# A change to a kernel

A Trainium2 kernel in Tile. Each change is traced through the code before it is run; then its result is given, and at the end why.

## The inputs

From the reference program:

~~~python
D_MODEL = 1024
BATCH = 1
SEQ = 128
DEPTH = 2
DEC_BATCH = 1
DEC_SEQ = 512
PAST_LEN = 128
GRID_W = 64
EPS = 1e-6
CHUNK = 64
SHORT_CONV = 3
N_EVEN = (DEPTH + 1) // 2
N_ODD = DEPTH // 2
HY_W = D_MODEL // 2
HY_ORDER = 2
HY_EMB = 33
HY_BANDS = (HY_EMB - 1) // 2
HY_FILTER_HIDDEN = 64
HY_TARGET = 1e-2
HY_FAST = 0.3
HY_SLOW = 1.5
M_HEADS = 4
M_DH = (D_MODEL // 2) // M_HEADS
M_W = M_HEADS * M_DH
EV_CONV = 3 * HY_W + 2 * M_W
EV_PROJ = EV_CONV + 2 * M_W + 4 * M_HEADS
EV_OUT_IN = HY_W + M_W
SSD_INNER = 2 * D_MODEL
SSD_HEADDIM = 64
SSD_HEADS = SSD_INNER // SSD_HEADDIM
SSD_GROUPS = 8
SSD_HPG = SSD_HEADS // SSD_GROUPS
SSD_STATE = 128
SSD_CONV_DIM = SSD_INNER + 2 * SSD_GROUPS * SSD_STATE
OD_PROJ = SSD_INNER + SSD_CONV_DIM + 2 * SSD_HEADS
FFN_HIDDEN = -(-8 * D_MODEL // (3 * 256)) * 256
kernel_name = "hybrid_hyena_mlstm_ssd_prefix_diffusion_step"
~~~

The reference program's inputs, by name, type and shape:

~~~text
x_prompt: float32 [1, 128, 1024]
x_sample: float32 [1, 512, 1024]
state_mlstm_C: float32 [1, 1, 2, 4, 128, 128]
state_mlstm_n: float32 [1, 1, 2, 4, 128]
state_mlstm_m: float32 [1, 1, 2, 4]
state_ssd: float32 [1, 1, 2, 32, 64, 128]
c: float32 [1, 1024]
c_ctx: float32 [1024]
mod_w: float32 [2, 1024, 6144]
mod_b: float32 [2, 6144]
norm1_g: float32 [2, 1024]
norm2_g: float32 [2, 1024]
ffn_w1: float32 [2, 1024, 2816]
ffn_w3: float32 [2, 1024, 2816]
ffn_w2: float32 [2, 2816, 1024]
final_g: float32 [1024]
ev_in_w: float32 [1, 1024, 3600]
ev_conv_w: float32 [1, 3, 2560]
ev_conv_b: float32 [1, 2560]
hy_w1: float32 [1, 33, 64]
hy_b1: float32 [1, 64]
hy_w2: float32 [1, 64, 64]
hy_b2: float32 [1, 64]
hy_w3: float32 [1, 64, 2048]
hy_freq: float32 [1, 64]
hy_bias: float32 [1, 2, 512]
m_gate_b: float32 [1, 16]
m_norm_g: float32 [1, 512]
ev_out_w: float32 [1, 1024, 1024]
od_in_w: float32 [1, 1024, 6208]
od_conv_w: float32 [1, 3, 4096]
od_conv_b: float32 [1, 4096]
ssd_dt_bias: float32 [1, 2, 32]
ssd_A_log: float32 [1, 2, 32]
ssd_D: float32 [1, 32]
ssd_norm_g: float32 [1, 2048]
od_out_w: float32 [1, 2048, 1024]
~~~

## The kernel

This version passes the check below. Parts that the changes do not touch are left out, as marked.

~~~python
import numpy as np
import concourse.bass as bass
import concourse.tile as tile
from concourse import mybir
F32 = mybir.dt.float32
F32R = mybir.dt.float32r
BF16 = mybir.dt.bfloat16
AF = mybir.ActivationFunctionType
ALU = mybir.AluOpType
T = 640
NC = 128
TA = 384
SEGS = ((0, 128), (128, 384), (384, 640))
GRP = ((0, 384), (384, 640))
CLS = ((0, 128, 0), (128, 640, 1))
LAG = 3
HT = 1
HS = "f00 f01 e4 i00 i01 f10 f11 e4 i10 i11"
HM = (0, 1, 2)
MP = 0
NPL = 12
PD = "md"
PI = "md"
SC = lambda d, s: d < 4
NA=5
PAIRS = (0, 4, 1, 5, 2, 6, 3, 7)
CHUNKS = ((0, 6), (6, 12), (12, 17), (17, 22))
def weight_tiles(w):
    k, m = w.shape[0] // 128, w.shape[1] // 128
    return w.reshape(k, 128, m, 128).transpose(2, 0, 1, 3)
def units(tiles):
    t = tiles.reshape(-1, 8, 128, 128)
    return np.ascontiguousarray(t.transpose(0, 2, 1, 3))
def cols(v):
    return np.ascontiguousarray(v.reshape(-1, 128).T)
def layout(P):
    P = {k: np.asarray(v) for k, v in P.items()}
    A = {}
    x = np.concatenate([P["x_prompt"][0], P["x_sample"][0]], 0)
    A["x"] = np.ascontiguousarray(x.T.reshape(8, 128, T).transpose(1, 0, 2))
    cond = np.zeros((128, 8, 32), np.float32)
    cond[:, :, 0] = cols(P["c_ctx"])
    cond[:, :, 1] = cols(P["c"][0])
    A["cond"] = cond
    A["modw"] = np.ascontiguousarray(P["mod_w"].reshape(2, 8, 128, 6, 1024).transpose(0, 3, 1, 2, 4))
    A["modb"] = np.ascontiguousarray(
        np.repeat(P["mod_b"].reshape(2, 6, 8, 128).transpose(3, 0, 1, 2)[..., None], 2, -1))
    g = np.stack([P["norm1_g"][0], P["norm2_g"][0], P["norm1_g"][1], P["norm2_g"][1], P["final_g"]])
    A["ng"] = np.ascontiguousarray(np.repeat(g.reshape(5, 8, 128).transpose(2, 0, 1)[..., None], 2, -1))
    w13, w2 = [], []
    for l in range(2):
        a = np.stack([weight_tiles(P["ffn_w1"][l]), weight_tiles(P["ffn_w3"][l])], 1)
        w13.append(a.reshape(22, 2, 2, 4, 128, 128).transpose(0, 2, 4, 1, 3, 5).reshape(22, 2, 128, 1024))
        b = weight_tiles(P["ffn_w2"][l])
        w2.append(units(np.concatenate([b[:, s:e].reshape(-1, 128, 128) for s, e in CHUNKS])))
    A["w13"] = np.ascontiguousarray(np.stack(w13))
    A["w2"] = np.stack(w2)
    A["ident"] = np.eye(128, dtype=np.float32)
    even_layout(P, A)
    odd_layout(P, A)
    return A
def parts(x64):
    x = x64.astype(np.float32)
    b = x.view(np.uint32).astype(np.uint64)
    b = (b + 0x7FF + ((b >> 12) & 1)) & 0xFFFFF000
    hi = b.astype(np.uint32).view(np.float32).reshape(x.shape)
    return hi, (x64 - hi).astype(np.float32)
# ... lines 68 to 87 left out
def hy_feats(L, idx):
    f = np.float32
    t = np.linspace(0.0, 1.0, L, dtype=f)
    ang = f(2.0 * np.pi / L) * np.arange(L, dtype=f)[:, None] * np.linspace(1e-4, 15, 16, dtype=f)[None]
    feats = np.concatenate([t[:, None], np.cos(ang), -np.sin(ang)], -1).astype(f)
    feats = np.concatenate([feats, np.zeros((1, 33), f)], 0)
    t = np.concatenate([t, np.zeros(1, f)])
    return feats[idx].T, t[idx]
EV_ORDER = [0, 1, 4, 5, 8, 9, 2, 3, 6, 7, 10, 11]
def even_layout(P, A):
# ... lines 98 to 101 left out
    gb = np.zeros((128, 1), np.float32)
    for q, c in enumerate((0, 8, 4, 12)):
        wg[:, 32 * q:32 * q + 4] = w[:, 3584 + c:3588 + c]
        gb[32 * q:32 * q + 4, 0] = P["m_gate_b"][0][c:c + 4]
# ... lines 106 to 164 left out
    z, xs, B, C = (weight_tiles(w[:, a:b]) for a, b in ((0, 2048), (2048, 4096), (4096, 5120), (5120, 6144)))
# ... lines 166 to 202 left out
class Kern:
    def __init__(self, tc, I, O, dbg=None):
        self.tc, self.nc, self.I, self.O, self.dbg = tc, tc.nc, I, O, dbg
    def dump(self, name, tile_ap, idx=None):
        if self.dbg is not None and name in self.dbg:
            o = self.O[name]
            self.nc.gpsimd.dma_start(o if idx is None else o[idx], tile_ap)
    def build(self):
        tc = self.tc
        with tc.tile_pool(name="const", bufs=1) as cp, \
             tc.tile_pool(name="w", bufs=1) as wp, \
             tc.tile_pool(name="hbuf", bufs=1) as hp, \
             tc.tile_pool(name="tmp", bufs=1) as tp, \
             tc.tile_pool(name="dram", bufs=1, space=bass.MemoryType.DRAM) as dp:
# ... lines 217 to 219 left out
            rp = tc.tile_pool(name="root", bufs=1, side="right", reuse_waits="tile")
            self.rp = rp.__enter__()
            with self.psum("f", mm=3, aux=3, md=2):
# ... lines 223 to 225 left out
                self.xp.__exit__(None, None, None)
    def psum(self, name, **bufs):
        self.psb = bufs
        return self.PsumPhase(self, name)
    class PsumPhase:
        def __init__(self, k, name):
            self.k, self.pool = k, k.tc.tile_pool(name="ps" + name, bufs=1, space=bass.MemoryType.PSUM,
                                                  reuse_waits="tile")
        def __enter__(self):
            self.k.pp = self.pool.__enter__()
        def __exit__(self, *a):
            return self.pool.__exit__(*a)
    def tick(self, n=1):
        for _ in range(n):
            while self.bg:
                try:
                    next(self.bg[0])
                    break
                except StopIteration:
                    self.bg.pop(0)
    def settle(self):
        while self.bg and self.open:
            self.tick()
    def even(self):
        nc, tc, I = self.nc, self.tc, self.I
        right = dict(bufs=1, side="right", reuse_waits="tile")
        with tc.tile_pool(name="qkv", **right) as vp:
            with self.psum("s", mm=3, aux=2, nr=2, md=1), \
                 tc.tile_pool(name="mat", bufs=1, reuse_waits="tile") as matp, \
                 tc.tile_pool(name="filt", **right) as fp:
# ... lines 256 to 268 left out
            with self.psum("m", mm=3, aux=4, md=1):
                with tc.tile_pool(name="ml", **right) as mp:
# ... lines 271 to 278 left out
        with self.psum("h", fw=4, iv=3, md=1), tc.tile_pool(name="mat", bufs=1, reuse_waits="tile") as matp, \
             tc.tile_pool(name="hy", **right) as yp:
# ... lines 281 to 283 left out
            for c in range(4):
                z = yp.tile([128, 641], F32, name=f"z{c}")
# ... lines 286 to 308 left out
    def y_tiles(self, ds):
        for d in ds:
            self.yH.append(self.hb("H", d))
            self.yL.append(self.hb("L", d))
    def hyena_in(self, p, get):
        self.cvd = self.dp.tile([12, 128, 641], F32, name="cvd")
        for b, ct in enumerate(EV_ORDER):
            y = self.t(p, (128, 641), "stage", 2)
            self.conv(self.block(get, (13 + b) * 8, self.hH, self.hL), y, self.evcw[:, ct])
            self.nc.sync.dma_start(self.cvd[ct], y)
    def ev_out(self, part, ds, tag="mm"):
        i = 4 * part
        for d in ds:
            j = 32 + 4 * PAIRS.index(d) if part else 4 * d
            p = self.block(self.get, j, self.yH[i:i + 4], self.yL[i:i + 4], tag)
            self.residual(d, p, self.modA[0, 2])
    def conv_pads(self, p, n=2):
        nc = self.nc
        self.U, self.nconv = [], 0
        for i in range(n):
            u = p.tile([128, 643], F32, name=f"U{i}")
            nc.gpsimd.memset(u[:, 0:130:129], 0.0)
            nc.gpsimd.memset(u[:, 642:643], 0.0)
            self.U.append(u)
    def load_mats(self, p):
        nc, I = self.nc, self.I
        self.fwd = {}
        for q in range(4):
            for s in range(2):
                m = p.tile([128, 2, 256], F32R, name=f"fwd{q}{s}")
                nc.gpsimd.dma_start(m, I["fwd"][q, s])
                self.fwd[q, s] = m
        self.fwdc = p.tile([128, 2, 2, 128], F32R, name="fwdc")
        nc.gpsimd.dma_start(self.fwdc, I["fwdc"])
    def load_inv(self, p):
        nc, I = self.nc, self.I
        self.inv = {}
        for q in range(4):
            for s in range(2):
                m = p.tile([128, 2, 258], F32R, name=f"inv{q}{s}")
                nc.gpsimd.dma_start(m, I["inv"][q, s])
                self.inv[q, s] = m
        self.invc = p.tile([128, 2, 2, 132], F32R, name="invc")
        nc.gpsimd.dma_start(self.invc, I["invc"])
        self.fix = p.tile([128, 258], F32R, name="fix")
        nc.gpsimd.dma_start(self.fix, I["fix"])
        self.hyb = self.cp.tile([128, 2, 4], F32, name="hyb")
        nc.sync.dma_start(self.hyb, I["hyb"])
    def split(self, src, h, lo, eng=None):
        self.nc.scalar.activation(h, src, AF.Copy)
        (eng or self.nc.vector).tensor_tensor(lo, src, h.bitcast(F32), op=ALU.subtract)
# ... lines 360 to 364 left out
        nc.scalar.activation(a, ps, AF.Identity, scale=fr, bias=fb)
# ... lines 366 to 373 left out
    def filter_loads(self, p):
        self.fl = {"feats": [self.t(p, (33, 512), "kb", 6) for b in range(3)]}
        self.nc.sync.dma_start(self.fl["feats"][0], self.I["feats"][:, 0:512])
        for k, shape in (("hyw1", (33, 64)), ("hyv", (64, 3)), ("hyw2", (64, 64)), ("hyw3", (64, 2048)),
                         ("delta", (128, 512)), ("negt", (128, 12)), ("sgn", (128, 1))):
            self.fl[k] = p.tile(list(shape), F32, name=k)
            q = self.nc.sync if k in ("hyw1", "hyv", "hyw2") else self.nc.scalar
            q.dma_start(self.fl[k], self.I[k])
        for b in (1, 2):
            self.nc.sync.dma_start(self.fl["feats"][b], self.I["feats"][:, 512 * b:512 * b + 512])
    def filter(self, p):
        nc, f_ = self.nc, self.fl
        hv = f_["hyv"]
        fb = p.tile([64, 2], F32, name="hyfb")
        nc.vector.tensor_scalar(fb, hv[:, 1:3], hv[:, 0:1], None, op0=ALU.mult)
        h2 = p.tile([64, 1536], F32, name="h2")
# ... lines 390 to 399 left out
        self.hnorm = self.cp.tile([128, 2, 2, 4], F32, name="hnorm")
        self.kd = self.dp.tile([2, 4, 128, 2, 512], F32, name="kd")
        self.kdc = self.dp.tile([2, 2, 128, 512], F32, name="kdc")
        tt, pool, add, sub = nc.vector.tensor_tensor, nc.gpsimd.tensor_tensor, ALU.add, ALU.subtract
        fl = lambda v: v.rearrange("p a b -> p (a b)")
        for o, half in [(o, h) for o in range(2) for h in range(2)]:
            acc = self.t(p, (128, 2, 256), "kacc", 1)
            parts_ = []
            for ut in range(2):
# ... lines 409 to 415 left out
                H = self.t(p, (128, 4, 256), "kb", 6, F32R)
                L = self.t(p, (128, 4, 256), "kb", 6, F32R)
# ... lines 418 to 420 left out
            for q in range(4):
                ps = self.ps("aux")
                for f in range(2):
                    for ut in range(2):
                        H, L = parts_[ut]
# ... lines 426 to 440 left out
            H = self.t(p, (128, 2, 256), "kb", 6, F32R)
            L = self.t(p, (128, 2, 256), "kb", 6, F32R)
# ... lines 443 to 453 left out
    def windowed(self, p, h2, o, half, c0, tcol, acc, first):
# ... lines 455 to 457 left out
        for j in range(2):
            win = self.t(p, (128, 2, 256), "win", 1)
            ps = self.ps("aux")
            for i in range(2):
                F = 2 * j + i
# ... lines 463 to 479 left out
        return s, kw[1]
    def hy_norm(self, acc, li, o, half, rows):
        nc = self.nc
        ps = self.ps("aux")
        for c in range(2):
            for j in range(2):
                nc.tensor.matmul(ps[:, c:c + 1], acc[0:rows, j, 128 * c:128 * c + 128], self.ones[0:rows, 0:1],
                                 start=j == 0, stop=j == 1)
        v = self.hnorm[:, li, o]
        nc.vector.reciprocal(v[:, 2 * half:2 * half + 2], ps[:, 0:2])
    def shifts(self, pool, p, scale=1.0, bias=0.0):
        t = self.t(pool, (128, 2), "shifts", 4)
        self.nc.vector.tensor_scalar(t, p[1][:, 256:258], scale, bias, op0=ALU.mult, op1=ALU.add)
        return t
    def conv(self, p, y, w, raw=None):
        nc = self.nc
        U = self.U[self.nconv % len(self.U)]
# ... lines 497 to 511 left out
    def hy_forward(self, p, half, o):
        nc = self.nc
        fl = lambda v: v.rearrange("p a b -> p (a b)")
        pa, pd, pc = self.ps("fw"), self.ps("fw"), self.ps("fw")
# ... lines 516 to 534 left out
        Y = {}
        for par in range(2):
            C, S = self.ps("fw"), self.ps("fw")
# ... lines 538 to 555 left out
        C = self.ps("fw")
# ... lines 557 to 568 left out
    def hy_inverse(self, p, half, o, Y):
        nc = self.nc
        for ci in range(2):
# ... lines 572 to 576 left out
            U, V = self.ps("iv"), self.ps("iv")
# ... lines 578 to 589 left out
            for q, nm in enumerate(("re", "im")):
                H, L = Y[nm, 2]
# ... lines 592 to 621 left out
    def mlstm_in(self, p, get):
        nc, I = self.nc, self.I
        gb = self.cp.tile([128, 1], F32, name="gateb")
        nc.sync.dma_start(gb, I["gateb"])
        self.evcw = self.cp.tile([128, 20, 4], F32, name="evcw")
        nc.sync.dma_start(self.evcw, I["evcw"])
        self.od = self.dp.tile([4, 128, T], F32, name="od")
        self.G1 = p.tile([128, T], F32, name="gates")
        self.k4 = p.tile([128, 4, T], F32, name="k4")
        self.q4 = p.tile([128, 4, T], F32, name="q4")
        self.v4 = [p.tile([128, 4, 129], F32, name=f"v4{c}") for c in range(5)]
# ... lines 633 to 675 left out
    def mlstm(self, p):
        nc, I = self.nc, self.I
# ... lines 678 to 680 left out
        for k, shape in (("m0c", (128, 1)), ("dl", (128, 4, 128)),
                         ("sel", (128, 2, 128)), ("mng", (128, 4))):
            mk[k] = p.tile(list(shape), F32, name=k)
# ... lines 684 to 686 left out
        idb = p.tile([128, 128], BF16, name="idb")
        nc.vector.tensor_copy(idb, self.ident)
        mkb = p.tile([128, 2, 128], BF16, name="mkb")
        nc.gpsimd.dma_start(mkb, I["msk"])
        ab = self.t(p, (128, T), "r", 10)[64:128]
        e = self.t(p, (128, T), "r", 10)[64:128]
        nc.scalar.activation(ab, G1[64:128], AF.Abs)
        nc.scalar.activation(e, ab, AF.Exp, scale=-1.0)
        l1 = self.log1p([self.t(p, (128, T), "r", 10)[64:128] for _ in range(3)], e)
        LF = self.t(p, (128, T), "r", 10)[0:64]
        stt(LF, G1[64:128], 0.0, l1, op0=ALU.min, op1=ALU.subtract)
        M = p.tile([64, T], F32, name="Mt")
        B = self.t(p, (128, T), "r", 10)[0:64]
# ... lines 700 to 702 left out
        def rv(a, s, e):
            return a[:, e - 1:(s - 1 if s else None):-1]
# ... lines 705 to 712 left out
        MN = p.tile([128, T], F32, name="MN")
        nc.vector.tensor_tensor(MN[64:128], B, M, op=ALU.subtract)
        MP = p.tile([128, 5], F32, name="MP")
# ... lines 716 to 720 left out
        UL = []
        for d in range(2):
            t = p.tile([128, T], F32, name=f"UL{d}")
# ... lines 724 to 730 left out
        ends = p.tile([128, 2, 2, 5, 4], F32, name="ends")
# ... lines 732 to 751 left out
        C = {}
        for d in range(2):
            t = p.tile([128, 4, 129], F32, name=f"C0{d}")
# ... lines 755 to 757 left out
        for d, c in seq:
# ... lines 759 to 768 left out
            for hp in range(2):
                ps = self.ps("aux")
                for i in range(2):
                    h = 2 * hp + i
                    o_ = ps[:, 129 * i:129 * i + 129]
                    nc.tensor.matmul(o_, kw[:, h], v4[c][:, h], start=True, stop=True)
                    if c:
                        stt(new[:, h], C[d, c][:, h], we[:, 4 + h:5 + h], o_, op0=ALU.mult, op1=ALU.add)
# ... lines 777 to 780 left out
            else:
                nc.sync.dma_start(self.O["mC"][d], new)
        ss = p.tile([128, 5, 4], F32, name="m_ss")
        hs = []
        for c in range(5):
            cs = slice(128 * c, 128 * c + 128)
            RH = self.t(p, (128, 4, 128), "RH", 2)
            mn = MN[64:128, cs].unsqueeze(1).to_broadcast([64, 4, 128])
            nc.gpsimd.tensor_copy(RH[0:64], mk["dl"][0:64])
            nc.vector.tensor_tensor(RH[64:128], mn, mk["dl"][64:128], op=ALU.mult)
# ... lines 791 to 793 left out
            S = self.ps("aux")
            for h in range(4):
                nc.tensor.matmul(S[:, 128 * h:128 * h + 128], k4[:, h, cs], q4[:, h, cs], start=True, stop=True)
            SW, QA = [], []
            for d in range(2):
                g = self.ps("aux")
                nc.tensor.matmul(g, UL[d][:, cs], RH.rearrange("p h t -> p (h t)"), start=True, stop=False)
                nc.tensor.matmul(g.rearrange("p (h t) -> p h t", h=4), idb,
                                 mkb[:, d].unsqueeze(1).to_broadcast([128, 4, 128]), start=False, stop=True)
                W = self.t(p, (128, 512), "r", 10)
                nc.scalar.activation(W, g, AF.Exp)
# ... lines 805 to 807 left out
                if c:
                    g = self.ps("aux")
                    nc.tensor.matmul(g, mk["sel"][64:128, d], RH2.rearrange("p h t -> p (h t)"),
                                     start=True, stop=True)
                    W = self.t(p, (128, 512), "r", 10)
                    nc.scalar.activation(W, g, AF.Exp)
# ... lines 814 to 816 left out
            pm = self.ps("aux")
            nc.tensor.transpose(pm[:, 0:64], M[0:64, cs], self.ident[0:64, 0:64])
            em = self.t(p, (128, 64), "em", 2)
            nc.scalar.activation(em, pm[:, 0:64], AF.Exp, scale=-1.0)
            h_ = self.t(p, (128, 4, 128), f"kS{c}")
            for hp in range(2):
                den = self.t(p, (128, 2, 2), "den", 2)
                nums = {}
                for d in range(2):
                    ps = self.ps("aux")
                    for i in range(2):
                        h = 2 * hp + i
                        o_ = ps[:, 129 * i:129 * i + 129]
                        nc.tensor.matmul(o_, SW[d][:, 128 * h:128 * h + 128], v4[c][:, h], start=True, stop=c == 0)
                        if c:
                            nc.tensor.matmul(o_, QA[d][:, h], C[d, c][:, h], start=False, stop=True)
                        nums[d, i] = o_
                    nc.scalar.activation(den[:, d], ps[:, 128:258:129], AF.Abs)
# ... lines 835 to 837 left out
                for i in range(2):
                    o_ = h_[:, 2 * hp + i]
                    nc.scalar.activation(o_, nums[0, i][:, 0:128], AF.Copy, scale=den[:, 0, i:i + 1])
                    stt(o_, nums[1, i][:, 0:128], den[:, 1, i:i + 1], o_, op0=ALU.mult, op1=ALU.add)
            hs.append(h_)
            sq = self.t(p, (128, 4, 128), "r", 10)
            nc.gpsimd.tensor_tensor(sq, h_, h_, op=ALU.mult)
            nc.vector.tensor_reduce(ss[:, c], sq, axis=mybir.AxisListType.X, op=ALU.add)
        r = p.tile([128, 20], F32, name="m_r")
        self.rsqrt(r, ss.rearrange("p c h -> p (c h)"), 1.0 / 128, p.tile([128, 20], F32, name="m_rv"),
                   p.tile([128, 20], F32, name="m_rt"))
        for c in range(5):
            self.dump("mh", hs[c], c)
            nc.vector.tensor_tensor(hs[c], hs[c], r[:, 4 * c:4 * c + 4].unsqueeze(2).to_broadcast([128, 4, 128]),
                                    op=ALU.mult)
        for h in range(4):
            y = k4[:, h]
            sg = self.t(p, (128, T), "r", 10)
            nc.sync.dma_start(sg, self.od[h])
            for s, e_ in GRP:
                ps = self.ps("aux")
                for c in range(s // 128, e_ // 128):
                    nc.tensor.transpose(ps[:, 128 * c - s:128 * c - s + 128], hs[c][:, h], self.ident)
                stt(y[:, s:e_], ps[:, 0:e_ - s], mk["mng"][:, h:h + 1], sg[:, s:e_], op0=ALU.mult, op1=ALU.mult)
    def odd(self):
        nc, tc, I = self.nc, self.tc, self.I
        right = dict(bufs=1, side="right", reuse_waits="tile")
        xd = self.dp.tile([8, 128, T], F32, name="xd")
        for d in range(8):
            nc.sync.dma_start(xd[d], self.x[d])
        self.xp.__exit__(None, None, None)
        with tc.tile_pool(name="yz", **right) as zp:
            self.zp, self.yz = zp, []
            acc = zp.tile([128, T], F32, name="sacc")
            ng = zp.tile([128, 16], F32, name="sng")
            nc.scalar.dma_start(ng, I["sng"])
            with tc.tile_pool(name="gate", **right) as self.gp:
                with tc.tile_pool(name="ssd", **right) as sp:
                    get = self.ssd(sp, acc)
                self.open_x(xd)
                yH, yL, get = self.od_out(acc, ng, get)
        def last(d):
            p = self.block(get, 96 + 4 * PAIRS.index(d), yH, yL, "ab")
            self.residual(d, p, self.modA[1, 2])
        self.ffn(1, last)
        self.final()
    def od_out(self, acc, ng, gates):
        nc, tc, I = self.nc, self.tc, self.I
        right = dict(bufs=1, side="right", reuse_waits="tile")
        g1 = self.modA[1, 2]
        with tc.tile_pool(name="yk", **right) as kp, tc.tile_pool(name="nrmo", **right) as self.nq:
            yH, yL = [], []
            for k in range(12):
                if k == 8:
                    for _ in gates:
                        pass
                H, L = [self.t(kp, (128, T), f"h{x}{k}", 1, F32R) if k < 8 else self.hb(x, k - 4) for x in "HL"]
                y = self.yz[k // 2][:, k % 2]
                nc.scalar.activation(H, y, AF.Copy, scale=ng[:, k:k + 1])
                nc.vector.scalar_tensor_tensor(L, y, ng[:, k:k + 1], H.bitcast(F32), op0=ALU.mult, op1=ALU.subtract)
                yH.append(H)
                yL.append(L)
            rs = self.rstd_from([acc], 1.0 / 2048)
            get = self.stream(I["odow"])
            self.bg.append(self.mod(1, [v for v in range(6) if v not in HM], self.nq))
            oH, oL = [], []
            for k in range(12, 16):
                H, L = [self.hb(x, k - 12) for x in "HL"]
                y = self.yz[k // 2][:, k % 2]
                nc.vector.scalar_tensor_tensor(y, y, ng[:, k:k + 1], rs, op0=ALU.mult, op1=ALU.mult)
                self.split(y, H, L)
                oH.append(H)
                oL.append(L)
            for d in range(8):
                pr = self.block(get, d * 12, yH, yL, "ab")
                t = self.t(self.nq, (128, T), "ot", 2)
                for s, e in SEGS:
                    c = 0 if s == 0 else 1
                    q, o = (pr[0], 0) if s < TA else (pr[1], TA)
                    nc.vector.scalar_tensor_tensor(t[:, s:e], q[:, s - o:e - o], g1[:, d, c:c + 1], rs[:, s:e],
                                                   op0=ALU.mult, op1=ALU.mult)
                nc.gpsimd.tensor_tensor(self.x[d], self.x[d], t, op=ALU.add)
                self.tick(2)
            self.tick(99)
        return oH, oL, get
    def open_x(self, src):
        self.xp = self.tc.tile_pool(name="xres", bufs=1, reuse_waits="tile")
        p = self.xp.__enter__()
        self.x = [p.tile([128, T], F32, name=f"x{d}") for d in range(8)]
        if src is not None:
            self.load_x(src)
    def load_x(self, src):
        for d in range(8):
            self.nc.sync.dma_start(self.x[d], src[d])
    def ssd(self, p, acc):
        nc, I = self.nc, self.I
        stt = nc.vector.scalar_tensor_tensor
        get = self.stream(I["odw"], NPL)
        fl = lambda v: v.rearrange("p a b -> p (a b)")
        self.conv_pads(p, 1)
        cw = p.tile([128, 32, 4], F32, name="odcw")
# ... lines 939 to 941 left out
        for n, shape in (("dtv", (128, 2)), ("sD", (128, 16)), ("onq", (128, 2)), ("onv", (128, 1)),
                         ("dmask", (128, 4))):
            k[n] = p.tile(list(shape), F32, name=n)
            nc.scalar.dma_start(k[n], I[n])
        for n, shape in (("selv", (128, 2, 128)), ("ind", (128, 2, 2, 128))):
            k[n] = p.tile(list(shape), F32R, name=n)
            nc.gpsimd.dma_start(k[n], I[n])
        idb = p.tile([128, 128], BF16, name="idb")
        nc.gpsimd.dma_start(idb, I["ident"])
        mkb = p.tile([128, 2, 128], BF16, name="mkb")
        nc.gpsimd.dma_start(mkb, I["msk"])
        pd, pb = self.blocks(get, ((0, "mm"), (8, "aux")), self.hH, self.hL, ((0, 4), (4, 8)))
        QT, VT = self.ssd_dt(p, k, pd)
        i0 = 8
        for g in range(8):
            if g % 4 == 0:
                LT, RV, R = self.ssd_rows(p, k, QT, VT, g // 4)
            cv = {}
            for nm, ct, b in (("B", 16 + g, 0), ("C", 24 + g, 1), ("x", 2 * g, 2), ("x", 2 * g + 1, 3)):
                pr = self.block(get, i0 + 8 * b, self.hH, self.hL) if g + b else pb
                if nm == "x":
                    if b == 2:
# ... lines 964 to 971 left out
            self.ssd_group(p, k, g, cv, LT, RV, R, idb, mkb)
            i0 += 32
            if g >= LAG:
                self.ssd_gate(get, i0, g - LAG, acc)
                i0 += 16
        return (self.ssd_gate(get, i0 + 16 * i, 8 - LAG + i, acc) for i in range(LAG))
    def ssd_gate(self, get, i0, g, acc):
        nc, p = self.nc, self.gp
        for b in range(2):
            pr = self.block(get, i0 + 8 * b, self.hH, self.hL)
            th = self.t(p, (128, 641), "th", 1)
            u = self.t(p, (128, T), "zu", 2)
            for gg, (s, e) in enumerate(GRP):
                nc.vector.tensor_tensor(u[:, s:e], pr[gg][:, 0:e - s], self.rb[:, s:e], op=ALU.mult)
            hb = self.shifts(p, pr, 0.5)
            for s, e, c in CLS:
                nc.scalar.activation(th[:, s:e], u[:, s:e], AF.Tanh, scale=0.5, bias=hb[:, c:c + 1])
                nc.scalar.activation(u[:, s:e], u[:, s:e], AF.Identity, scale=0.5, bias=hb[:, c:c + 1])
            nc.vector.scalar_tensor_tensor(u, th[:, 0:T], 1.0, u, op0=ALU.add, op1=ALU.mult)
            y = self.yz[g][:, b]
# ... lines 992 to 997 left out
    def ssd_dt(self, p, k, pr):
        nc = self.nc
        q = [t[:, j] for t in [self.t(self.zp, (128, 2, T), f"yz{3 + i}") for i in range(4)] for j in range(2)]
        v, ab, e, rst = q[0:4]
# ... lines 1002 to 1008 left out
        nc.scalar.activation(e, ab, AF.Exp, scale=-1.0)
# ... lines 1010 to 1012 left out
        nA = p.tile([128, 1], F32, name="negA")
# ... lines 1014 to 1016 left out
        V = e
# ... lines 1018 to 1025 left out
        ve = p.tile([64, 5], F32, name="vend")
# ... lines 1027 to 1033 left out
        ps = self.ps("aux")
        for c in range(5):
            nc.tensor.transpose(ps[:, 64 * c:64 * c + 64], er[0:64, 128 * c:128 * c + 128], self.ident[0:64, 0:64])
        self.ec = p.tile([128, 5, 64], F32, name="ec")
# ... lines 1038 to 1042 left out
        ps = self.ps("aux")
        nc.tensor.matmul(ps[:, 0:320], self.ones[0:64], dv, start=True, stop=True)
        self.dec = p.tile([128, 5, 64], F32, name="dec")
# ... lines 1046 to 1054 left out
    def ssd_rows(self, p, k, QT, VT, s):
        nc = self.nc
        LT = []
        RV = self.t(p, (128, T), "RV", 1, F32R)
# ... lines 1059 to 1070 left out
        R = []
# ... lines 1072 to 1079 left out
    def ssd_group(self, p, k, g, cv, LT, RV, R, idb, mkb):
        nc, I = self.nc, self.I
# ... lines 1082 to 1087 left out
        S = {}
# ... lines 1089 to 1105 left out
        E, W, EA = {}, {}, {}
        def decays(c):
            for d in range(2):
                ps = self.ps(PD)
                nc.tensor.matmul(ps, LT[d][bd, 128 * c:128 * c + 128], fl(R[c][bd]), start=True, stop=False)
                nc.tensor.matmul(ps.rearrange("p (h l) -> p h l", h=4), idb,
                                 mkb[:, d].unsqueeze(1).to_broadcast([128, 4, 128]), start=False, stop=True)
                E[c, d] = self.t(p, (128, 4, 128), f"E{d}", 3 - d)
                nc.scalar.activation(fl(E[c, d]), ps, AF.Exp)
            nc.vector.tensor_tensor(E[c, 0], E[c, 0], E[c, 1], op=ALU.add)
# ... lines 1116 to 1145 left out
        def inter_decays(c):
            EA[c] = EA[c + 1] = self.t(p, (128, 2, 2, 256), "EA", 1)
            for d in range(2):
                ps = self.ps(PI)
                for b in range(2):
                    nc.tensor.matmul(ps[:, 256 * b:256 * b + 256], k["ind"][bd, d, b],
                                     RV[bd, 128 * c:128 * c + 256], start=True, stop=True)
                nc.scalar.activation(fl(EA[c][:, d]), ps, AF.Exp)
# ... lines 1154 to 1177 left out
    def ps(self, tag="mm"):
        if tag == "ab":
            self.flip = not self.flip
            tag = ("mm", "aux")[self.flip]
        return self.pp.tile([128, 512], F32, name=tag, tag=tag, bufs=self.psb[tag])
    def hb(self, x, k, n=T):
        return self.t(self.hp, (128, 644), f"h{x}{k}", 1, F32R)[:, 0:n]
    def t(self, pool, shape, tag, bufs=1, dt=F32):
        return pool.tile(list(shape), dt, name=tag, tag=tag, bufs=bufs)
    def consts(self):
        nc, cp, I = self.nc, self.cp, self.I
        cond = self.t(self.tp, (128, 256), "modev")
        nc.sync.dma_start(cond.rearrange("p (k c) -> p k c", k=8), I["cond"])
        self.ones = cp.tile([128, 128], F32, name="ones")
# ... lines 1192 to 1195 left out
        self.ident = cp.tile([128, 128], F32, name="ident")
        nc.sync.dma_start(self.ident, I["ident"])
        self.ng = cp.tile([128, 5, 8, 2], F32, name="ng")
        nc.sync.dma_start(self.ng, I["ng"])
        self.modb = cp.tile([128, 2, 6, 8, 2], F32, name="modb")
# ... lines 1201 to 1203 left out
    def raw_unit(self, src):
        r = self.t(self.wp, (128, 1024), "wraw", 3)
        self.nc.sync.dma_start(r, src)
        return r
    def mod(self, l, which, pool=None):
        nc = self.nc
        def load(i):
            src = self.I["modw"][l, which[i // 8], i % 8]
            if pool in (None, self.wp):
                return self.raw_unit(src)
            r = self.t(pool, (128, 1024), "modr", 2)
            nc.sync.dma_start(r, src)
            return r
        n = 8 * len(which)
        rs = [load(i) for i in range(1 if pool in (None, self.wp) else 2)]
        for i, v in enumerate(which):
# ... lines 1220 to 1223 left out
                ps = ps if k else self.ps("md")
# ... lines 1225 to 1233 left out
            pt = self.ps("md")
            for h in range(2):
                nc.tensor.transpose(pt[:, 128 * h:128 * h + 128], ev[:, 128 * h:128 * h + 128], self.ident)
            m = self.cp.tile([128, 8, 2], F32, name=f"mod{l}_{v}")
# ... lines 1238 to 1245 left out
            self.open = False
    def rstd_bc(self, order=range(8), add=None, n=7, sq=(("acc", 1), ("sq", 4))):
        nc = self.nc
        accs = []
        for i, d in enumerate(order):
            t = self.t(self.nq, (128, T), *sq[i > 0]) if i or sq[0] else self.t(self.rp, (128, T), "rb")
            nc.scalar.activation(t, self.x[d], AF.Square)
            if 0 < i < n:
                (add or nc.vector.tensor_tensor)(accs[0], accs[0], t, op=ALU.add)
            else:
                accs.append(t)
            yield
        self.rb = self.rstd_from(accs, 1.0 / 1024)
        yield
    def rstd_from(self, accs, scale):
        nc = self.nc
        tag = "nr" if "nr" in self.psb else "md"
        pc = self.ps(tag)
        for b in range(5):
            for i, a in enumerate(accs):
                nc.tensor.matmul(pc[:, b:b + 1], a[:, 128 * b:128 * b + 128], self.ones[:, 0:1],
                                 start=i == 0, stop=i == len(accs) - 1)
        r = self.t(self.nq, (128, 5), "rst", 2)
        ri = self.t(self.nq, (128, 5), "rsti", 2)
        v = self.t(self.nq, (128, 5), "rstv", 2)
        self.rsqrt(ri, pc[:, 0:5], scale, v, r)
        dg = accs[-1]
        rb = self.t(self.rp or self.nq, (128, T), "rb", 1)
        for s, e in GRP:
            b0, b1 = s // 128, e // 128
            out = self.ps(tag)
            nc.vector.tensor_tensor(dg[:, s:e].rearrange("p (b t) -> p b t", t=128),
                                    self.ident.unsqueeze(1).to_broadcast([128, b1 - b0, 128]),
                                    ri[:, b0:b1].unsqueeze(2).to_broadcast([128, b1 - b0, 128]), op=ALU.mult)
            for b in range(b0, b1):
                nc.tensor.matmul(out[:, 128 * b - s:128 * b - s + 128], self.ones, dg[:, 128 * b:128 * b + 128],
                                 start=True, stop=True)
            nc.scalar.activation(rb[:, s:e], out[:, 0:e - s], AF.Copy)
        return rb
    def rsqrt(self, out, ms, scale, v, t):
        nc = self.nc
        nc.vector.tensor_scalar(v, ms, scale, 1e-6, op0=ALU.mult, op1=ALU.add)
        nc.scalar.activation(t, v, AF.Sqrt)
        nc.vector.reciprocal(out, t)
        nc.vector.tensor_tensor(t, out, out, op=ALU.mult)
        nc.vector.tensor_tensor(t, t, v, op=ALU.mult)
        nc.vector.tensor_scalar(t, t, -0.5, 1.5, op0=ALU.mult, op1=ALU.add)
        nc.vector.tensor_tensor(out, out, t, op=ALU.mult)
    def norm_h(self, gi, A, sh):
        with self.tc.tile_pool(name=f"nrm{gi}", bufs=1, side="right", reuse_waits="tile") as self.nq:
            self.norm_h_(A, sh)
    def norm_h_(self, A, sh):
        nc = self.nc
        for _ in self.rstd_bc(sq=(("acc", 1), ("sq", 2))):
            pass
        rb = self.rb
        self.hH, self.hL = [], []
        for d in range(8):
            hH, hL = self.hb("H", d), self.hb("L", d)
            tt = self.t(self.nq, (128, T), "nt", 2)
            for s, e, c in CLS:
                nc.vector.scalar_tensor_tensor(tt[:, s:e], self.x[d][:, s:e], A[:, d, c:c + 1], rb[:, s:e],
                                               op0=ALU.mult, op1=ALU.mult)
            if d % 2:
# ... lines 1310 to 1319 left out
    def unit_split(self, src, eng=None):
        r = self.raw_unit(src.rearrange("p k c -> p (k c)"))
        h, lo = [self.t(self.wp, (128, 1024), f"w{x}", 2, F32R) for x in ("hi", "lo")]
        self.split(r, h, lo, eng)
        return h, lo
    def stream(self, src, pool=0):
        nc = self.nc
        have = {}
        def get(i):
            u = i // 8
            if u not in have:
                if len(have) > 1:
                    del have[min(have)]
                have[u] = self.unit_split(src[u], nc.gpsimd if u < pool else None)
            h, lo = have[u]
            j = (i % 8) * 128
            return h[:, j:j + 128], lo[:, j:j + 128]
        return get
    def block(self, get, i0, rh, rl, tag="mm"):
        return self.blocks(get, [(i0, tag)], rh, rl)[0]
    def blocks(self, get, which, rh, rl, ks=None):
        nc = self.nc
        n, T_ = len(rh), rh[0].shape[-1]
        P = [(self.ps(tag)[:, 0:384], self.ps(tag)[:, 0:T_ - 384]) for _, tag in which]
        for k0, k1 in ks or ((0, n),):
            for (i0, _), (pA, pB) in zip(which, P):
                for k in range(k0, k1):
                    h, lo = get(i0 + k)
                    f, l = k == 0, k == n - 1
                    nc.tensor.matmul(pA, h, rh[k][:, 0:384], start=f, stop=False)
                    nc.tensor.matmul(pB, h, rh[k][:, 384:T_], start=f, stop=False)
                    nc.tensor.matmul(pA, h, rl[k][:, 0:384], start=False, stop=False)
                    nc.tensor.matmul(pB, h, rl[k][:, 384:T_], start=False, stop=False)
                    nc.tensor.matmul(pA, lo, rh[k][:, 0:384], start=False, stop=l)
                    nc.tensor.matmul(pB, lo, rh[k][:, 384:T_], start=False, stop=l)
        self.tick()
        return P
    def ffn(self, l, last):
        nc = self.nc
        g2 = self.modA[l, 5]
        right = dict(bufs=1, side="right", reuse_waits="tile")
        with self.tc.tile_pool(name=f"hT{l}", **right) as hq, self.tc.tile_pool(name=f"fw{l}", **right) as wq:
            with self.tc.tile_pool(name=f"ffn{l}", **right) as fp:
                X = self.norm_quads(hq, fp, self.modA[l, 4], self.modA[l, 3], last)
                get2 = self.stream(self.I["w2"][l])
                i2 = 0
                for j0, j1 in CHUNKS:
                    uH, uL = [], []
                    for j in range(j0, j1):
                        H, L = self.hidden(fp, wq, self.I["w13"][l, j], X, j - j0, j == 0)
                        uH.append(H)
                        uL.append(L)
                    if l == 0 and j1 == 22:
                        raw = self.raw_h(fp, self.modA[1, 1], self.modA[1, 0])
                    for d in range(8):
                        self.residual(d, self.block(get2, i2, uH, uL, "ab"), g2)
                        i2 += j1 - j0
                        if l == 0 and j1 == 22:
                            next(raw)
                if l == 0:
                    next(raw)
    def raw_h(self, p, A, sh):
        nc = self.nc
        self.nq = p
        rstd = self.rstd_bc(add=nc.gpsimd.tensor_tensor, sq=(None, ("u", 4)))
        self.hH, self.hL = [], []
        for d in range(8):
            H, L = [self.hb(x, (d + 4) % 8, 642) for x in "HL"]
            nc.scalar.activation(H[:, 640:642], sh[:, d], AF.Copy)
            nc.gpsimd.tensor_tensor(L[:, 640:642], sh[:, d], H[:, 640:642].bitcast(F32), op=ALU.subtract)
            for s, e, c in CLS:
                nc.scalar.activation(H[:, s:e], self.x[d][:, s:e], AF.Copy, scale=A[:, d, c:c + 1])
                nc.vector.scalar_tensor_tensor(L[:, s:e], self.x[d][:, s:e], A[:, d, c:c + 1],
                                               H.bitcast(F32)[:, s:e], op0=ALU.mult, op1=ALU.subtract)
            self.hH.append(H)
            self.hL.append(L)
            next(rstd)
            yield
        next(rstd)
        yield
    def norm_quads(self, hq, fp, A, sh, last):
        nc = self.nc
        X = {}
        N = 322
        vec, sub = nc.vector.tensor_tensor, ALU.subtract
        def parts_of(n, p, nms, tag):
            H, L = (self.t(p, (128, n), f"h{x}{tag}", 1, F32R) for x in "HL")
            for i, nm in enumerate(nms):
                X[nm] = tuple(v[:, N * i:N * i + N] for v in (H, L))
            return H, L
        self.nq = fp
        rstd = self.rstd_bc(PAIRS, nc.gpsimd.tensor_tensor, NA, (None, ("u", 4)))
        for k in range(4):
            b = []
            for d in (k, k + 4):
                tt = self.t(fp, (128, 2 * N), "nt", 4)
                nc.gpsimd.tensor_copy(tt.rearrange("p (h n) -> p h n", n=N)[:, :, 0:2],
                                      sh[:, d].unsqueeze(1).to_broadcast([128, 2, 2]))
                last(d)
                for s, e, o, c in ((0, 128, 2, 0), (128, 320, 2, 1), (320, 640, 4, 1)):
                    if SC(d, s):
                        nc.scalar.activation(tt[:, s + o:e + o], self.x[d][:, s:e], AF.Copy, scale=A[:, d, c:c + 1])
                    else:
                        nc.vector.tensor_scalar(tt[:, s + o:e + o], self.x[d][:, s:e], A[:, d, c:c + 1], None,
# ... lines 1424 to 1426 left out
            b1, b2 = b
            P1 = parts_of(2 * N, hq, (("B11", k), ("T1", k)), f"B{k}")
            P2 = parts_of(2 * N, self.hp, (("B21", k), ("B22", k)), f"{k + 4}")
            P3 = parts_of(3 * N, hq, (("T2", k), ("T3", k), ("T4", k)), f"T{k}")
            a, z, z2 = slice(0, N), slice(N, 2 * N), slice(N, 3 * N)
            self.split(b1[:, a], P1[0][:, a], P1[1][:, a])
            pool, other = (nc.gpsimd.tensor_tensor, nc.gpsimd) if k < 3 else (vec, None)
            self.split(b2, *P2, other)
            t = self.t(fp, (128, 1024), "wg", 2)
            pool(t[:, z], b2[:, z], b1[:, z], op=sub)
            vec(b1[:, z], b1[:, z], b1[:, a], op=sub)
# ... lines 1438 to 1444 left out
    def hidden(self, p, wq, src, X, slot, first):
        nc = self.nc
        N = 322
        r1, r2 = [self.raw_unit(src[i]) for i in range(2)]
        A = {"A11": r1[:, 0:512], "A21": r1[:, 512:1024], "A12": r2[:, 0:512], "A22": r2[:, 512:1024]}
        pool, vec, add, sub = nc.gpsimd.tensor_tensor, nc.vector.tensor_tensor, ALU.add, ALU.subtract
# ... lines 1451 to 1455 left out
        W = {}
        for nms, wp, tag, bufs in ((("A11", "A12"), self.wp, "", 2), (("S4", "S2"), wq, "f", 2),
                                   (("S3", "S1"), p, "g", 1), (("A22",), p, "e", 1)):
            h, lo = (self.t(wp, (128, 512 * len(nms)), *(("wg", 2) if tag == "g" else ("w" + x + tag, bufs)), F32R)
                     for x in ("hi", "lo"))
            for i, nm in enumerate(nms):
                c = slice(512 * i, 512 * i + 512)
                self.split(A[nm], h[:, c], lo[:, c])
                W[nm] = h[:, c], lo[:, c]
        def product(ps, a, b, k):
            h, lo = (v[:, 128 * k:128 * k + 128] for v in W[a])
            xh, xl = X[b, k]
            nc.tensor.matmul(ps, h, xh, start=k == 0, stop=False)
            nc.tensor.matmul(ps, h, xl, start=False, stop=False)
            nc.tensor.matmul(ps, lo, xh, start=False, stop=k == 3)
        ab = ("A11", "B11"), ("A12", "B21"), ("S4", "B22"), ("S2", "T2"), ("S3", "T3"), ("S1", "T1"), ("A22", "T4")
        ahead = (0, 1, 2, 3, 6) if first else (0, 1, 2)
        P = {i: self.ps("ab")[:, 0:N] for i in ahead}
        order = [(i, k) for i in ahead for k in range(4)]
        for i, k in sorted(order, key=lambda o: o[1] == 3) if first else order:
            product(P[i], *ab[i], k)
        def more(i):
            if i not in P:
                P[i] = self.ps("ab")[:, 0:N]
                for k in range(4):
                    product(P[i], *ab[i], k)
            return P[i]
        rb1, rb2 = self.rb[:, 0:320], self.rb[:, 320:640]
        u = self.t(p, (128, N), "ft", 2)
        s0, u3, s1, c22 = [v[:, N * i:N * i + N] for v in [self.t(p, (128, 2 * N), "nt", 4) for _ in range(2)]
                           for i in range(2)]
        nc.scalar.activation(u, P[0], AF.Copy)
        vec(s0, P[1], u, op=add)
        pool(s0[:, 2:N], s0[:, 2:N], rb1, op=mul)
        nc.scalar.activation(s0[:, 2:130], s0[:, 2:130], AF.Silu, bias=s0[:, 0:1])
        nc.scalar.activation(s0[:, 130:N], s0[:, 130:N], AF.Silu, bias=s0[:, 1:2])
        nc.scalar.activation(s1, P[2], AF.Copy)
        vec(u, more(3), u, op=add)
        vec(u3, more(4), u, op=add)
        p5 = more(5)
        vec(u, p5, u, op=add)
        vec(c22, p5, u3, op=add)
        pool(s1, s1, u, op=add)
        pool(s1[:, 2:N], s1[:, 2:N], rb2, op=mul)
        nc.scalar.activation(s1[:, 2:N], s1[:, 2:N], AF.Silu, bias=s1[:, 1:2])
        pool(c22[:, 2:N], c22[:, 2:N], rb2, op=mul)
        vec(u3, u3, more(6), op=sub)
        vec(u3[:, 2:N], u3[:, 2:N], rb1, op=mul)
        self.tick()
        H, L = [self.hb(x, slot) if slot < 4 else self.t(p, (128, T), "u", 4, F32R) for x in "HL"]
        stt(s0[:, 2:130], u3[:, 2:130], u3[:, 0:1], s0[:, 2:130], op0=add, op1=mul)
        stt(s0[:, 130:N], u3[:, 130:N], u3[:, 1:2], s0[:, 130:N], op0=add, op1=mul)
        stt(s1[:, 2:N], c22[:, 2:N], c22[:, 1:2], s1[:, 2:N], op0=add, op1=mul)
        self.split(s0[:, 2:N], H[:, 0:320], L[:, 0:320])
        self.split(s1[:, 2:N], H[:, 320:640], L[:, 320:640])
        return H, L
    def residual(self, d, p, g):
        for s, e in SEGS:
            c = 0 if s == 0 else 1
            q, o = (p[0], 0) if s < TA else (p[1], TA)
            self.nc.vector.scalar_tensor_tensor(self.x[d][:, s:e], q[:, s - o:e - o], g[:, d, c:c + 1],
                                                self.x[d][:, s:e], op0=ALU.mult, op1=ALU.add)
    def final(self):
        with self.tc.tile_pool(name="nrmf", bufs=1, side="right", reuse_waits="tile") as self.nq:
            self.final_()
    def final_(self):
        nc = self.nc
        g = self.ng[:, 4, :, 0:1]
        xg = {}
        for d in (2, 5, 7):
            xg[d] = self.t(self.nq, (128, T), f"xg{d}")
            nc.scalar.activation(xg[d], self.x[d], AF.Copy, scale=g[:, d])
        for _ in self.rstd_bc(sq=(("acc", 1), ("sq", 2))):
            pass
        rb = self.rb
        for d in range(8):
            if d in xg:
                nc.gpsimd.tensor_tensor(xg[d], xg[d], rb, op=ALU.mult)
            else:
                xg[d] = self.t(self.nq, (128, T), "nt", 3)
                nc.vector.scalar_tensor_tensor(xg[d], self.x[d], g[:, d], rb, op0=ALU.mult, op1=ALU.mult)
            nc.sync.dma_start(self.O["y"][:, d, :], xg[d])
OUTS = {"y": (128, 8, T), "mC": (2, 128, 4, 129), "m": (2, 4, 1), "sS": (8, 2, 128, 256)}
LOG1P = [1.9999999998090061, 0.6666667902642587, 0.3999871124729074, 0.28620207400155695, 0.2139856057490361, 0.24393907879219473]
def kernel(**inputs):
    import concourse.bacc as bacc
    from concourse.bass_utils import run_bass_kernel_spmd
    A = layout(inputs)
    nc = bacc.Bacc("TRN2", target_bir_lowering=False, num_devices=1)
    I = {k: nc.dram_tensor("in_" + k, v.shape, mybir.dt.from_np(v.dtype), kind="ExternalInput").ap()
         for k, v in A.items()}
    O = {k: nc.dram_tensor("out_" + k, s, F32, kind="ExternalOutput").ap() for k, s in OUTS.items()}
    with tile.TileContext(nc, schedule_with_timeline_sim=True) as tc:
        Kern(tc, I, O).build()
    r = run_bass_kernel_spmd(nc, [{"in_" + k: v for k, v in A.items()}], core_ids=[0])
    return unpack({k: r.results[0]["out_" + k] for k in OUTS})
def unpack(R):
    y = R["y"].transpose(1, 0, 2).reshape(1024, T).T
    C = R["mC"].transpose(0, 2, 1, 3)[None, None]
    f = np.ascontiguousarray
    return (f(y[None, :128]), f(y[None, 128:]), f(C[..., :128]), f(C[..., 128]), R["m"].reshape(1, 1, 2, 4),
            f(R["sS"].reshape(8, 2, 128, 4, 64).transpose(1, 0, 3, 4, 2).reshape(1, 1, 2, 32, 64, 128)))
DBG = {"mh": (5, 128, 4, 128), "G1": (128, T), "LF": (64, T), "u": (64, T), "k4": (128, 4, T)}
~~~

## The check

Each version is built for the chip and then run in the instruction-level simulator with its race detector on. The run must end, and the outputs must be finite and agree with the reference within bounds. A version can fail by a data race, a semaphore race, a deadlock, NaN or inf, wrong values, a read of memory that it has not written, or a refusal by the build. The simulator fills memory that was never written with NaN and refuses most reads of bytes that still belong to an earlier tile. Tile gives a tile its slot at its first write; tiles of one tag take their slots in the order in which the code first writes them, while other ready work may be reordered; a deadlock over slots is found when the kernel is built. The race detector takes semaphore waits and drains, with what follows from them, as order. Queue order serves between TensorE's matmuls and transposes, except in the row-tile case below; on another engine it does not order a compute instruction's write after an earlier compute instruction's read, whatever the distance. It also counts as data races, when nothing orders them, two engines on one PSUM bank and 32-partition quadrant, reads included; two matmuls from different row tiles of one tiling mode into one bank and quadrant; and two Pool instructions in which different Q7 cores both read or both write the same 16 partitions, the cores being counted from each operand's start partition. A wait on an engine's compute instruction covers its earlier compute instructions. Most reads of SBUF or PSUM bytes last written under another tensor's name are refused, padding included.

## Change 1, to the kernel above

~~~diff
--- before.py
+++ after.py
@@ -19,6 +19,8 @@
 HM = (0, 1, 2)
 MP = 0
 NPL = 12
+XG = (range(8), (1, 3, 5))
+DQ = (0, 1, 0, 1)
 PD = "md"
 PI = "md"
 SC = lambda d, s: d < 4
@@ -880,7 +882,6 @@
             p = self.block(get, 96 + 4 * PAIRS.index(d), yH, yL, "ab")
             self.residual(d, p, self.modA[1, 2])
         self.ffn(1, last)
-        self.final()
     def od_out(self, acc, ng, gates):
         nc, tc, I = self.nc, self.tc, self.I
         right = dict(bufs=1, side="right", reuse_waits="tile")
@@ -1371,6 +1372,10 @@
                         uL.append(L)
                     if l == 0 and j1 == 22:
                         raw = self.raw_h(fp, self.modA[1, 1], self.modA[1, 0])
+                    if l == 1 and j1 == 22:
+                        self.nq = fp
+                        self.finish(hq, i2, uH, uL, g2)
+                        break
                     for d in range(8):
                         self.residual(d, self.block(get2, i2, uH, uL, "ab"), g2)
                         i2 += j1 - j0
@@ -1511,30 +1516,70 @@
         return H, L
     def residual(self, d, p, g):
         for s, e in SEGS:
-            c = 0 if s == 0 else 1
-            q, o = (p[0], 0) if s < TA else (p[1], TA)
-            self.nc.vector.scalar_tensor_tensor(self.x[d][:, s:e], q[:, s - o:e - o], g[:, d, c:c + 1],
-                                                self.x[d][:, s:e], op0=ALU.mult, op1=ALU.add)
-    def final(self):
-        with self.tc.tile_pool(name="nrmf", bufs=1, side="right", reuse_waits="tile") as self.nq:
-            self.final_()
-    def final_(self):
+            self.residual_part(d, *((p[0], 0) if s < TA else (p[1], TA)), s, e, g)
+    def finish(self, p, i0, uH, uL, g2):
         nc = self.nc
         g = self.ng[:, 4, :, 0:1]
-        xg = {}
-        for d in (2, 5, 7):
-            xg[d] = self.t(self.nq, (128, T), f"xg{d}")
-            nc.scalar.activation(xg[d], self.x[d], AF.Copy, scale=g[:, d])
-        for _ in self.rstd_bc(sq=(("acc", 1), ("sq", 2))):
-            pass
-        rb = self.rb
-        for d in range(8):
-            if d in xg:
-                nc.gpsimd.tensor_tensor(xg[d], xg[d], rb, op=ALU.mult)
-            else:
-                xg[d] = self.t(self.nq, (128, T), "nt", 3)
-                nc.vector.scalar_tensor_tensor(xg[d], self.x[d], g[:, d], rb, op0=ALU.mult, op1=ALU.mult)
-            nc.sync.dma_start(self.O["y"][:, d, :], xg[d])
+        n = len(uH)
+        for gi, (s, e) in enumerate(GRP):
+            get = self.stream(self.I["w2"][1])
+            accs = []
+            o2 = [self.t(p, (128, 2, e - s), f"h{'HL'[gi]}T{i}") for i in range(4)]
+            out = lambda d: o2[d // 2][:, d % 2]
+            for d in range(8):
+                q = self.ps("ab")[:, 0:e - s]
+                for k in range(n):
+                    h, lo = get(i0 + d * n + k)
+                    nc.tensor.matmul(q, h, uH[k][:, s:e], start=k == 0, stop=False)
+                    nc.tensor.matmul(q, h, uL[k][:, s:e], start=False, stop=False)
+                    nc.tensor.matmul(q, lo, uH[k][:, s:e], start=False, stop=k == n - 1)
+                x = self.x[d][:, s:e]
+                for a, b in SEGS:
+                    if s <= a < e:
+                        self.residual_part(d, q, s, a, b, g2)
+                t = self.t(p, (128, 644), f"h{'HL'[d % 2]}B{d // 2}")[:, s:e]
+                nc.scalar.activation(t, x, AF.Square)
+                if 0 < d < 7:
+                    nc.vector.tensor_tensor(accs[0], accs[0], t, op=ALU.add)
+                else:
+                    accs.append(t)
+                if d in XG[gi]:
+                    nc.scalar.activation(out(d), x, AF.Copy, scale=g[:, d])
+            rb = self.rstd_grp(p, accs, s, e)
+            for d in range(8):
+                if d in XG[gi]:
+                    nc.gpsimd.tensor_tensor(out(d), out(d), rb[1], op=ALU.mult)
+                else:
+                    nc.vector.scalar_tensor_tensor(out(d), self.x[d][:, s:e], g[:, d], rb[0], op0=ALU.mult,
+                                                   op1=ALU.mult)
+                if d % 2:
+                    (nc.sync, nc.scalar)[gi and DQ[d // 2]].dma_start(self.O["y"][:, d - 1:d + 1, s:e], o2[d // 2])
+    def rstd_grp(self, p, accs, s, e):
+        nc = self.nc
+        n = (e - s) // 128
+        pc = self.ps("md")
+        for b in range(n):
+            for i, a in enumerate(accs):
+                nc.tensor.matmul(pc[:, b:b + 1], a[:, 128 * b:128 * b + 128], self.ones[:, 0:1],
+                                 start=i == 0, stop=i == len(accs) - 1)
+        w = self.t(self.nq, (128, 32), "rst")
+        r, ri, v = (w[:, 8 * i:8 * i + n] for i in range(3))
+        self.rsqrt(ri, pc[:, 0:n], 1.0 / 1024, v, r)
+        dg = accs[-1]
+        nc.vector.tensor_tensor(dg.rearrange("p (b t) -> p b t", t=128),
+                                self.ident.unsqueeze(1).to_broadcast([128, n, 128]),
+                                ri.unsqueeze(2).to_broadcast([128, n, 128]), op=ALU.mult)
+        q = self.ps("md")
+        for b in range(n):
+            nc.tensor.matmul(q[:, 128 * b:128 * b + 128], self.ones, dg[:, 128 * b:128 * b + 128],
+                             start=True, stop=True)
+        rb = self.t(self.nq, (128, 384), "rbf")[:, 0:e - s]
+        nc.scalar.activation(rb, q[:, 0:e - s], AF.Copy)
+        return q[:, 0:e - s], rb
+    def residual_part(self, d, q, o, s, e, g):
+        c = 0 if s == 0 else 1
+        self.nc.vector.scalar_tensor_tensor(self.x[d][:, s:e], q[:, s - o:e - o], g[:, d, c:c + 1],
+                                            self.x[d][:, s:e], op0=ALU.mult, op1=ALU.add)
 OUTS = {"y": (128, 8, T), "mC": (2, 128, 4, 129), "m": (2, 4, 1), "sS": (8, 2, 128, 256)}
 LOG1P = [1.9999999998090061, 0.6666667902642587, 0.3999871124729074, 0.28620207400155695, 0.2139856057490361, 0.24393907879219473]
 def kernel(**inputs):
~~~

### Trace

1. Hunks in order.
- Constants `XG` (which `d` ACT pre-scales, per group) and `DQ` (queue per output pair) appear.
- `odd` drops `self.final()`, and with it pool `nrmf`.
- `ffn` for `l == 1`, `j1 == 22` sets `self.nq = fp`, calls `self.finish(hq, i2, uH, uL, g2)` and breaks.
- `residual` now calls `residual_part`.
- `final` and `final_` are replaced by `finish` and `rstd_grp`. They use PSUM tags `mm`, `aux`, `md`, pool `hq` tags `hHB0..hLB3`, `hHT0..3`, `hLT0..3`, and pool `fp` tags `rst` (128,32) and `rbf` (128,384). The output DMA moves pairs `O["y"][:, d-1:d+1, s:e]`.

2. `residual` rewrite. For (0,128) the call is `residual_part(d, p[0], 0, 0, 128, g)`, c = 0. For (128,384) it is p[0], 0, c = 1. For (384,640) it is p[1], 384, columns 0:256, c = 1. These are the old slices. In `finish` the call is `residual_part(d, q, s, a, b, g2)`: group 0 takes a = 0 and 128 with offset 0; group 1 takes only a = 384 with offset 384, so q[:, 0:256]. Every column of `x` is updated once.

3. Weight indices. Chunks 6, 6 and 5 bring `i2` to 8*17 = 136. `finish` starts there with n = 5. First trip d = 0: tiles 136..140, unit 17. Middle d = 4: 156..160, units 19 and 20. Last d = 7: 171..175, unit 21, the last of 22. The layout puts `b[:, s:e]` with d outermost, so `i0 + d * n + k` matches. Does group 1 find its units deleted? It opens a new `self.stream`, so `have` is empty and unit 17 is loaded again. Tags `whi`, `wlo` have two slots and at most two units are held.

4. Hidden operands. `uH[k]`, `uL[k]` for k = 0..3 are `hb` tiles and k = 4 is tag `u`, four slots. Does anything in `finish` take a slot of those before group 1 has read them? `finish` allocates no `h{x}{k}` tile in `hp` and no `u`. The split wrote 0:320 and 320:640, so slices 0:384 and 384:640 are fully written. These operands survive both passes.

5. Matmul groups. `q = self.ps("ab")[:, 0:e - s]` takes one bank of 512 fp32; widths are 384 and 256. Start is set on the first product at k = 0 and stop on `lo * uH` at k = 4: 15 matmuls, one group alone in its bank. All operands are F32R as in `blocks`. `mm` and `aux` have three slots each; the reader of each q is the `residual_part` that follows directly, so the slots come free in code order.

6. Squares in `hB` tags. `t = self.t(p, (128, 644), f"h{'HL'[d % 2]}B{d // 2}")[:, s:e]` gives HB0, LB0, HB1, ... LB3. `parts_of(2 * N, hq, ...)` used the same tags with 644 columns and one slot. Are the X operands B11 and T1 still wanted? Their last reader is `product` in `hidden` for j = 21, traced before `finish`; the new tile waits for that release. Only s:e is written, and every reader uses that slice. In group 0, accs[0] is HB0, d = 1..6 add into it, d = 7 appends LB3. No tag repeats inside a group.

7. Can group 1 deadlock over HB0? Its d = 0 square needs the release of group 0's accs[0], whose last readers are the `pc` matmuls in `rstd_grp`, traced earlier and dependent on nothing in group 1. LB3 is released after the `q` matmuls of the same call. The waits only point backwards.

8. `rstd_grp` arithmetic. `a` is already a slice of e-s columns, so local `128 * b` for b = 0..2 or 0..1 is in range. `pc` columns 0..n-1 are each a closed group over two accs. A later start clears bits in the bank, not data (the Trainium skill, "PSUM — Partial Sum Buffer"), and finished columns need no more adding. `rsqrt(ri, pc[:, 0:n], ..., v, r)` has out = w[8:8+n], v = w[16:16+n], t = w[0:n]; v is written first, then t, then out. The unwritten gaps of `w` are never read. `dg` is overwritten after the pc matmuls read it, a tracked write after read.

9. Is `rst` sound with one buffer? Earlier in `fp`, `rstd_from` asked for `"rst", 2` with (128,5); the new call asks for the default 1 with (128,32). The size is the maximum over the tag, and other tags such as `kb` already carry unequal shapes. The unequal `bufs` has no printed counterpart in one pool. One slot would be functionally enough: group 1's `w` is first written after group 0's `ri` was read. Whether the builder objects is not settled by the printed lines.

10. `md` bank and its readers. `pc` and `q` fill two slots; group 1 reuses them after group 0's readers. ACT copies `q` to `rbf`, and VectorE reads `rb[0]`, the PSUM bank, in group 1 for d = 0, 2, 4, 6, 7. Could these two reads collide? Both access one tile, and Tile serializes a same-bank pair of two engines within a tensor. In group 0 all d are in `XG[0]`, so VectorE does not read q there. Pool receives only `rb[1]`, an SBUF tile, which keeps the rule that GpSimd cannot touch PSUM. The VectorE operation has one PSUM tensor, one SBUF tensor and a [P,1] scalar: legal.

11. Output tiles. Group 0 uses `hHT0..3`, (128,2,384) = 3072 B inside the old 966*4 = 3864 B; group 1 uses `hLT0..3`, 2048 B. T2..T4 were last read in `hidden` j = 21. Is each pair whole before its DMA? Group 0: ACT writes all eight, Pool multiplies both halves, then DMA at odd d. Group 1: d = 1, 3, 5 by ACT then Pool; 0, 2, 4, 6, 7 by VectorE before DMA at 1, 3, 5, 7. Both halves are written each time. The value x*g*rb is the same as before in either order. Pool operands all start at partition 0, so each core keeps its own 16 partitions.

12. DMA queues. `gi and DQ[d // 2]` is 0 in group 0 and 0,1,0,1 in group 1: sync or scalar. Shapes are [128,2,384] or [128,2,256] on both sides, and destination columns are disjoint. All 8 by 640 columns are covered. The tile pool outlives the traced DMAs, and the release waits on them.

13. Space. `fp` grows by `rbf` 1536 B and `rst` by 96 B per slot, at most 1728 B, at the FFN peak. The total cannot be formed: parts of `consts`, `hidden` and `build` are left out. The visible pools (xres 20480, wp 28672, hp 41216, hq about 51600, wq 16384, fp about 35700 before that growth, rb 2560) come to some 196600 B, plus the growth, constants, `tmp` and unseen tiles, against about 212992 B. The margin is real but not wide.

14. Left-out lines in `build`, `consts`, `hidden`, `norm_quads` and `mod` do not decide the steps above, apart from the space. The control flow after `break` reaches `if l == 0`, false, and the pools close.

15. Weighing. No ordering, index or coverage fault was found. The riskiest new access is the shared read of `q` by ACT and VectorE, closed by the same-tile bank serialization in step 10. What remains is a build refusal through `bufs` of `rst` or space, possible but unsupported by a printed line. The forecast is that the version passes.

Verdict before the run: it passes the check (chance of passing: 82 in 100).

### Result

The version was refused by the build.

~~~text
AssertionError: In a pool, same tags must have the same bufs, align_bytes and offset, but bufs 1 != 2 or align_bytes 32 != 32 or offset None != None for rst
  line 1377, in ffn: self.finish(hq, i2, uH, uL, g2)
  line 1548, in finish: rb = self.rstd_grp(p, accs, s, e)
  line 1565, in rstd_grp: w = self.t(self.nq, (128, 32), "rst")
  line 1187, in t: return pool.tile(list(shape), dt, name=tag, tag=tag, bufs=bufs)
~~~

## Trying a fix

Step 9 found this: "bufs 1 != 2 ... for rst" sets the default 1 of `w = self.t(self.nq, (128, 32), "rst")` against the 2 of `rstd_from`, both in pool `fp`. The repair gives the new request 2; the other reused tags already agree.

~~~diff
--- before.py
+++ after.py
@@ -1563,5 +1563,5 @@
                 nc.tensor.matmul(pc[:, b:b + 1], a[:, 128 * b:128 * b + 128], self.ones[:, 0:1],
                                  start=i == 0, stop=i == len(accs) - 1)
-        w = self.t(self.nq, (128, 32), "rst")
+        w = self.t(self.nq, (128, 32), "rst", 2)
         r, ri, v = (w[:, 8 * i:8 * i + n] for i in range(3))
         self.rsqrt(ri, pc[:, 0:n], 1.0 / 1024, v, r)
~~~

Both requests for `rst` in `fp` now carry 2, and neither names an alignment or offset. The two slots grow to 128 B each, at most 256 B per partition together, beside the 1536 B of `rbf`. The `hHB`, `hLB`, `hHT` and `hLT` tags use one buffer on both sides. What remains is a later refusal over space, or a fault in code that the build never reached; both look unlikely. Chance of passing: 87 in 100.

The patched version passed the check.

The run confirms that the request with two buffers builds and passes, though the patched version was not run on a chip. The patch cures the fault and keeps all of the change; it gives up only up to 128 B a partition for the second slot.

## Why change 1 failed

The rule is that every request for a tag in one pool declares the same slot count, alignment and offset; unequal shapes are allowed. The rule on these three comes from the builder's message, the two calls from the code, and the patched version built with the two shapes still unequal. Only the slot count differed here. Before the change, `rstd_from` was the one printed method that asked for this tag, always with the same count, and the final norm ran in its own pool `nrmf`.

On a chip. The build refuses this version, so no program exists and nothing reaches a chip.

The trace in hindsight. Step 9 went wrong. It quoted both sides, said that the unequal `bufs` had no printed counterpart in one pool, and then left open whether the builder objects; step 15 discounted that as unsupported. What was assumed is that a slot count that would work at run time would also be accepted. The printed code pointed the other way: `"u", 4`, `"nt", 4`, `"wg", 2` and `"kb", 6` each repeat their count at every printed use in a pool, even where the shapes differ, and `ps` passes one count per tag from `self.psb`. Among the printed lines, the only pair in one pool that broke this habit was the one that the new line made.

Step 13's growth of 96 B a slot holds: (128, 32) fp32 is 128 B a partition, and (128, 5) is 20 B padded to 32 B. The total stayed unformed and did not decide the case; the patched version, with both slots at the larger size, built.

To carry over. When a change requests a tile by a tag already used in the same pool, including through an alias such as `self.nq = fp`, compare the `bufs` of every request, and its `align_bytes` and `offset`, defaults included, because the builder refuses a mismatch even if the slots would suffice.
